# Scheduling around the entry to the seven-product blocks of the feed-forward: when the weight sums are started, a split of the high-part rounding, and the order of the last plain gate

A Trainium2 kernel in raw Bass, reviewed for correctness before it was run.

## The reference

~~~python
import math, functools
import jax, jax.numpy as jnp
from jax import lax
import numpy as np
D_MODEL = 1024
BATCH = 1
SEQ = 512
DEPTH = 2
CHUNK = 64
N_MIXERS = 4
HEAD_DIM = 64
ROT_DIM = HEAD_DIM // 4
ROPE_THETA = 500000.0
NORM_EPS = 1e-6
QBLK = 128
NEG_INF = -1e30
A_HEADS = D_MODEL // HEAD_DIM
A_KV_HEADS = 4
WINDOW = 128
WIN_CHUNKS = WINDOW // CHUNK
B_HEADS = D_MODEL // (2 * HEAD_DIM)
C_HEADS = D_MODEL // HEAD_DIM
C_LOOKBACK = 8
MAX_REL = 256
D_HEADS = D_MODEL // HEAD_DIM
D_KV_HEADS = 4
IDX_HEADS = 8
IDX_DIM = 64
TOPK_MAX = 256
D_FF = 2816
CONV_W = 3
A_IN = (A_HEADS + 2 * A_KV_HEADS) * HEAD_DIM
B_IN = 3 * B_HEADS * 2 * HEAD_DIM
C_IN = 3 * C_HEADS * HEAD_DIM
D_IN = (D_HEADS + 2 * D_KV_HEADS) * HEAD_DIM + IDX_HEADS * IDX_DIM + IDX_DIM + IDX_HEADS
kernel_name = 'hybrid_chunk_causal_interleaved_trunk'
def rms_norm(x, gain):
    xf = x.astype(jnp.float32)
    y = xf * lax.rsqrt(jnp.mean(xf * xf, axis=-1, keepdims=True) + NORM_EPS)
    return (y * gain.astype(jnp.float32)).astype(x.dtype)
def rope_tables(positions):
    inv_freq = jnp.power(ROPE_THETA, -jnp.arange(0, ROT_DIM, 2, dtype=jnp.float32) / ROT_DIM)
    ang = positions.astype(jnp.float32)[..., None] * inv_freq
    return jnp.cos(ang)[:, :, None, :], jnp.sin(ang)[:, :, None, :]
def apply_partial_rope(x, cos, sin):
    half = ROT_DIM // 2
    xr = x[..., :ROT_DIM].astype(jnp.float32)
    x1, x2 = xr[..., :half], xr[..., half:]
    rot = jnp.concatenate([x1 * cos - x2 * sin, x2 * cos + x1 * sin], axis=-1)
    return jnp.concatenate([rot.astype(x.dtype), x[..., ROT_DIM:]], axis=-1)
def chunk_band(x, n_chunks):
    nc = x.shape[0] // CHUNK
    xc = x.reshape((nc, CHUNK) + x.shape[1:])
    xp = jnp.pad(xc, [(n_chunks - 1, 0)] + [(0, 0)] * (xc.ndim - 1))
    idx = jnp.arange(nc)[:, None] + jnp.arange(n_chunks)[None, :]
    return xp[idx].reshape((nc, n_chunks * CHUNK) + x.shape[1:])
def band_valid(nc, n_chunks):
    src = jnp.arange(nc)[:, None] - (n_chunks - 1) + jnp.arange(n_chunks)[None, :]
    return jnp.repeat(src >= 0, CHUNK, axis=1)
def to_blocks(x):
    b, s = x.shape[:2]
    return jnp.moveaxis(x.reshape((b, s // QBLK, QBLK) + x.shape[2:]), 1, 0)
def from_blocks(y):
    nb, b, q = y.shape[:3]
    return jnp.moveaxis(y, 0, 1).reshape((b, nb * q) + y.shape[3:])
def sliding_sink_attention(h, w_in, sinks, w_out, cos, sin):
    b, s, _ = h.shape
    nc = s // CHUNK
    g = A_HEADS // A_KV_HEADS
    q, k, v = jnp.split(h @ w_in, [A_HEADS * HEAD_DIM, (A_HEADS + A_KV_HEADS) * HEAD_DIM], axis=-1)
    q = apply_partial_rope(q.reshape(b, s, A_HEADS, HEAD_DIM), cos, sin)
    k = apply_partial_rope(k.reshape(b, s, A_KV_HEADS, HEAD_DIM), cos, sin)
    v = v.reshape(b, s, A_KV_HEADS, HEAD_DIM)
    qc = q.reshape(b, nc, CHUNK, A_KV_HEADS, g, HEAD_DIM)
    band = functools.partial(chunk_band, n_chunks=WIN_CHUNKS)
    kb = jax.vmap(band)(k)
    vb = jax.vmap(band)(v)
    sc = jnp.einsum('bcqhgd,bckhd->bchgqk', qc, kb, preferred_element_type=jnp.float32) * HEAD_DIM ** -0.5
    valid = band_valid(nc, WIN_CHUNKS)[None, :, None, None, None, :]
    sc = jnp.where(valid, sc, NEG_INF)
    sink = jnp.broadcast_to(sinks.astype(jnp.float32).reshape(1, 1, A_KV_HEADS, g, 1, 1), sc.shape[:-1] + (1,))
    p = jax.nn.softmax(jnp.concatenate([sc, sink], axis=-1), axis=-1)[..., :-1]
    o = jnp.einsum('bchgqk,bckhd->bcqhgd', p.astype(v.dtype), vb)
    return o.reshape(b, s, A_HEADS * HEAD_DIM) @ w_out
def differential_attention(h, w_in, lam_q1, lam_k1, lam_q2, lam_k2, subln, w_out, cos, sin, lambda_init):
    b, s, _ = h.shape
    q, k, v = jnp.split(h @ w_in, 3, axis=-1)
    q = apply_partial_rope(q.reshape(b, s, B_HEADS * 2, HEAD_DIM), cos, sin).reshape(b, s, B_HEADS, 2, HEAD_DIM)
    k = apply_partial_rope(k.reshape(b, s, B_HEADS * 2, HEAD_DIM), cos, sin).reshape(b, s, B_HEADS, 2, HEAD_DIM)
    v = v.reshape(b, s, B_HEADS, 2 * HEAD_DIM)
    f32 = jnp.float32
    lam = (jnp.exp(jnp.sum(lam_q1.astype(f32) * lam_k1.astype(f32)))
           - jnp.exp(jnp.sum(lam_q2.astype(f32) * lam_k2.astype(f32))) + lambda_init)
    kchunk = jnp.arange(s) // CHUNK
    scale = HEAD_DIM ** -0.5
    def block(args):
        qb, n = args
        sc = jnp.einsum('bqhmd,bkhmd->bhmqk', qb, k, preferred_element_type=f32) * scale
        qchunk = (n * QBLK + jnp.arange(QBLK)) // CHUNK
        sc = jnp.where(kchunk[None, :] <= qchunk[:, None], sc, NEG_INF)
        p = jax.nn.softmax(sc, axis=-1)
        a = p[:, :, 0] - lam * p[:, :, 1]
        return jnp.einsum('bhqk,bkhe->bqhe', a.astype(v.dtype), v)
    o = from_blocks(lax.map(block, (to_blocks(q), jnp.arange(s // QBLK))))
    o = rms_norm(o, subln) * (1.0 - lambda_init)
    return o.reshape(b, s, B_HEADS * 2 * HEAD_DIM) @ w_out
def chunked_relpos_attention(h, w_in, rel_bias, w_out):
    b, s, _ = h.shape
    nc = s // CHUNK
    nband = C_LOOKBACK + 1
    q, k, v = [t.reshape(b, s, C_HEADS, HEAD_DIM) for t in jnp.split(h @ w_in, 3, axis=-1)]
    qpos = jnp.arange(CHUNK)[:, None]
    kpos = jnp.arange(nband * CHUNK)[None, :]
    rel = jnp.clip(C_LOOKBACK * CHUNK + qpos - kpos, -MAX_REL, MAX_REL) + MAX_REL
    bias = rel_bias.astype(jnp.float32)[:, rel]
    valid = band_valid(nc, nband)[:, None, None, :]
    scale = HEAD_DIM ** -0.5
    def one_sequence(args):
        qs, ks, vs = args
        qc = qs.reshape(nc, CHUNK, C_HEADS, HEAD_DIM)
        kb = chunk_band(ks, nband)
        vb = chunk_band(vs, nband)
        sc = jnp.einsum('cqhd,ckhd->chqk', qc, kb, preferred_element_type=jnp.float32) * scale + bias
        sc = jnp.where(valid, sc, NEG_INF)
        p = jax.nn.softmax(sc, axis=-1)
        o = jnp.einsum('chqk,ckhd->cqhd', p.astype(vs.dtype), vb)
        return o.reshape(s, C_HEADS * HEAD_DIM)
    o = lax.map(one_sequence, (q, k, v))
    return o @ w_out
def dsa_attention(h, w_in, idx_knorm, w_out, cos, sin):
    b, s, _ = h.shape
    g = D_HEADS // D_KV_HEADS
    topk = min(TOPK_MAX, s // 4)
    o1 = D_HEADS * HEAD_DIM
    o2 = o1 + D_KV_HEADS * HEAD_DIM
    o3 = o2 + D_KV_HEADS * HEAD_DIM
    o4 = o3 + IDX_HEADS * IDX_DIM
    o5 = o4 + IDX_DIM
    q, k, v, iq, ik, iw = jnp.split(h @ w_in, [o1, o2, o3, o4, o5], axis=-1)
    q = apply_partial_rope(q.reshape(b, s, D_HEADS, HEAD_DIM), cos, sin).reshape(b, s, D_KV_HEADS, g, HEAD_DIM)
    k = apply_partial_rope(k.reshape(b, s, D_KV_HEADS, HEAD_DIM), cos, sin)
    v = v.reshape(b, s, D_KV_HEADS, HEAD_DIM)
    iq = apply_partial_rope(iq.reshape(b, s, IDX_HEADS, IDX_DIM), cos, sin)
    ik = apply_partial_rope(rms_norm(ik, idx_knorm).reshape(b, s, 1, IDX_DIM), cos, sin)[:, :, 0]
    iw = iw.astype(jnp.float32) * IDX_HEADS ** -0.5
    kchunk = jnp.arange(s) // CHUNK
    gather = jax.vmap(lambda t, i: t[i])
    scale = HEAD_DIM ** -0.5
    def block(args):
        qb, iqb, iwb, n = args
        qchunk = (n * QBLK + jnp.arange(QBLK)) // CHUNK
        logits = jnp.einsum('bqhd,bkd->bqhk', iqb, ik, preferred_element_type=jnp.float32) * IDX_DIM ** -0.5
        score = jnp.einsum('bqh,bqhk->bqk', iwb, jax.nn.relu(logits))
        score = jnp.where(kchunk[None, None, :] <= qchunk[None, :, None], score, NEG_INF)
        _, sel = lax.top_k(score, topk)
        sel_valid = (sel // CHUNK) <= qchunk[None, :, None]
        ks = gather(k, sel)
        vs = gather(v, sel)
        sc = jnp.einsum('bqhgd,bqkhd->bhgqk', qb, ks, preferred_element_type=jnp.float32) * scale
        sc = jnp.where(sel_valid[:, None, None], sc, NEG_INF)
        p = jax.nn.softmax(sc, axis=-1)
        return jnp.einsum('bhgqk,bqkhd->bqhgd', p.astype(vs.dtype), vs)
    o = from_blocks(lax.map(block, (to_blocks(q), to_blocks(iq), to_blocks(iw), jnp.arange(s // QBLK))))
    return o.reshape(b, s, D_HEADS * HEAD_DIM) @ w_out
def conv_ffn(h, w_up, conv_w, conv_b, w_down):
    a, gate = jnp.split(h @ w_up, 2, axis=-1)
    a = lax.conv_general_dilated(a, conv_w[:, None, :], window_strides=(1,), padding=[(CONV_W - 1, 0)],
                                 dimension_numbers=('NWC', 'WIO', 'NWC'), feature_group_count=D_FF) + conv_b
    return (jax.nn.silu(a) * gate) @ w_down
def _n_layers_of(kind):
    return len(range(kind, DEPTH, N_MIXERS))
def setup_inputs(seed: int = 0) -> dict:
    key = jax.random.key(seed)
    ks = iter(jax.random.split(key, 32))
    f32 = jnp.float32
    def w(shape, fan_in):
        return jax.random.normal(next(ks), shape, f32) * fan_in ** -0.5
    def gain(shape):
        return 1.0 + 0.02 * jax.random.normal(next(ks), shape, f32)
    def small(shape, sc):
        return sc * jax.random.normal(next(ks), shape, f32)
    na, nb, nc, nd = (_n_layers_of(i) for i in range(N_MIXERS))
    x = jax.random.normal(next(ks), (BATCH, SEQ, D_MODEL), f32)
    offset = jax.random.randint(next(ks), (BATCH, 1), 0, 4096, dtype=jnp.int32)
    positions = (offset + jnp.arange(SEQ, dtype=jnp.int32)[None, :]).astype(jnp.int32)
    return {
        'x': x,
        'positions': positions,
        'attn_norm': gain((DEPTH, D_MODEL)),
        'ffn_norm': gain((DEPTH, D_MODEL)),
        'ffn_w_up': w((DEPTH, D_MODEL, 2 * D_FF), D_MODEL),
        'ffn_conv_w': w((DEPTH, CONV_W, D_FF), CONV_W),
        'ffn_conv_b': small((DEPTH, D_FF), 0.02),
        'ffn_w_down': w((DEPTH, D_FF, D_MODEL), D_FF),
        'a_w_in': w((na, D_MODEL, A_IN), D_MODEL),
        'a_sinks': small((na, A_HEADS), 0.5),
        'a_w_out': w((na, A_HEADS * HEAD_DIM, D_MODEL), A_HEADS * HEAD_DIM),
        'b_w_in': w((nb, D_MODEL, B_IN), D_MODEL),
        'b_lam_q1': small((nb, HEAD_DIM), 0.1),
        'b_lam_k1': small((nb, HEAD_DIM), 0.1),
        'b_lam_q2': small((nb, HEAD_DIM), 0.1),
        'b_lam_k2': small((nb, HEAD_DIM), 0.1),
        'b_subln': gain((nb, 2 * HEAD_DIM)),
        'b_w_out': w((nb, B_HEADS * 2 * HEAD_DIM, D_MODEL), B_HEADS * 2 * HEAD_DIM),
        'c_w_in': w((nc, D_MODEL, C_IN), D_MODEL),
        'c_rel_bias': small((nc, C_HEADS, 2 * MAX_REL + 1), 0.1),
        'c_w_out': w((nc, C_HEADS * HEAD_DIM, D_MODEL), C_HEADS * HEAD_DIM),
        'd_w_in': w((nd, D_MODEL, D_IN), D_MODEL),
        'd_idx_knorm': gain((nd, IDX_DIM)),
        'd_w_out': w((nd, D_HEADS * HEAD_DIM, D_MODEL), D_HEADS * HEAD_DIM),
        'final_norm': gain((D_MODEL,)),
    }
def reference(x, positions, attn_norm, ffn_norm, ffn_w_up, ffn_conv_w, ffn_conv_b, ffn_w_down,
              a_w_in, a_sinks, a_w_out, b_w_in, b_lam_q1, b_lam_k1, b_lam_q2, b_lam_k2, b_subln, b_w_out,
              c_w_in, c_rel_bias, c_w_out, d_w_in, d_idx_knorm, d_w_out, final_norm):
    cos, sin = rope_tables(positions)
    for i in range(DEPTH):
        j, kind = divmod(i, N_MIXERS)
        h = rms_norm(x, attn_norm[i])
        if kind == 0:
            y = sliding_sink_attention(h, a_w_in[j], a_sinks[j], a_w_out[j], cos, sin)
        elif kind == 1:
            lambda_init = 0.8 - 0.6 * math.exp(-0.3 * i)
            y = differential_attention(h, b_w_in[j], b_lam_q1[j], b_lam_k1[j], b_lam_q2[j], b_lam_k2[j],
                                       b_subln[j], b_w_out[j], cos, sin, lambda_init)
        elif kind == 2:
            y = chunked_relpos_attention(h, c_w_in[j], c_rel_bias[j], c_w_out[j])
        else:
            y = dsa_attention(h, d_w_in[j], d_idx_knorm[j], d_w_out[j], cos, sin)
        x = x + y
        x = x + conv_ffn(rms_norm(x, ffn_norm[i]), ffn_w_up[i], ffn_conv_w[i], ffn_conv_b[i], ffn_w_down[i])
    return rms_norm(x, final_norm)
_drawn_inputs = setup_inputs
def setup_inputs(seed=0):
    import zlib
    import numpy as np
    out = dict(_drawn_inputs(seed))
    spreads = {}
    factors = {'attn_norm': 2.726,
     'ffn_conv_b': 3.625,
     'a_sinks': 64.0,
     'b_lam_q2': 190.151,
     'b_subln': 49.122,
     'final_norm': 23.215}
    for name, (base, spread) in spreads.items():
        noise = np.random.default_rng([zlib.crc32(name.encode()), seed]).standard_normal(out[name].shape)
        drawn = base * np.exp(spread * noise) if base else spread * noise
        out[name] = __import__('jax').numpy.asarray(drawn.astype(out[name].dtype))
    for name, factor in factors.items():
        out[name] = (out[name] * factor).astype(out[name].dtype)
    return out
~~~

## The kernel before

This version passed the check below.

Parts that the change does not touch are left out, as marked.

~~~python
from contextlib import ExitStack
from itertools import chain
import math
import concourse.bass as bass
from concourse import mybir
P = 128
T = 512
NT = T // P
D = 1024
KC = D // P
HD = 64
UW = 384
F = 2816
FB = F // P
CONVW = 3
EPS = 1e-6
NEG = -1e30
SCALE = HD ** -0.5
THETA, ROT = 500000.0, HD // 4
HALF = ROT // 2
LAMBDA_INIT = 0.8 - 0.6 * math.exp(-0.3 * 1)
TWO_PI_PARTS = (6.28125, 0.0019350051879882812, 3.019916050561733e-07)
ROUND = 12582912.0
PI_BELOW = 3.1415925
UA, UB = 4, 8
FIRST_BACK = 3
OUT_BLOCKS = ((3, 3), (0, 3), (6, 2))
OUT_SLOT = (0, 1, 1)
OB = len(OUT_BLOCKS)
PHASES = {}
_first = _parts = 0
_landed = (0, 0)
PLAIN = (14, 6)
# ... lines 34 to 43 left out
ORDER = list(PHASES)
R_CONVW, R_CONVB, R_ATTN, R_FFN, R_SUBLN, R_ALL = 0, 66, 88, 96, 104, 105
CONSTS = 1 + HALF + 2
TURNED = 2
HK = KC // 2
HT = T // 2
QC = HK * P
HALF_D = D // 2
OPERANDS = ("B11", "B21", "B22", "T3", "T2", "T1", "T4")
NEGATED = ("T1", "T2")
SUM_COLS = 1024
ALU = mybir.AluOpType
ACT = mybir.ActivationFunctionType
AX = mybir.AxisListType
# ... lines 58 to 77 left out
def trunk(nc, x, positions, attn_norm, ffn_norm, ffn_w_up, ffn_conv_w, ffn_conv_b, ffn_w_down,
# ... lines 79 to 81 left out
    with ctx:
        def sb(name, shape, dt=F32, stack=ctx):
            return stack.enter_context(nc.sbuf_tensor(name, shape, dt))
        def sem(name):
            return ctx.enter_context(nc.semaphore(name))
# ... lines 87 to 173 left out
        w_sums = [nc.dram_tensor(f"w_sums{l}", (4 * HALF_D, (FB - PLAIN[l]) * P), F32) for l in range(2)]
# ... lines 175 to 187 left out
        SOURCE = {"B11": (0, 0), "B12": (0, 1), "B21": (1, 0), "B22": (1, 1),
# ... lines 189 to 195 left out
        ps = ctx.enter_context(nc.psum_tensor("ps", [P, 8, T], F32))
        PJ, TB, OBK = (0, 1), 6, 7
        OUT_BANKS = (3, 2, 5, 0, 1, TB, 4, OBK)
        LAST_MS = 4
        SQUARES_AT = (0, 3)
        OUT_AHEAD = (6, 7)
# ... lines 202 to 308 left out
        dve_self = sem("dve_self")
        def first_x(kc, t=None):
            if t is None:
                return ps[:, 4 + kc // 2, (kc % 2) * 2 * P:(kc % 2 + 1) * 2 * P]
# ... lines 313 to 342 left out
        def keys_by_parity(ap):
            return ap.rearrange("p (par t k) -> p t par k", par=2, t=NT)
        def shifted(kept, tensor, u, half):
            rows = slice(half * HD, (half + 1) * HD)
            return (kept[rows, 1, 0:(NT - 1) * P].rearrange("p (t d) -> p t d", t=NT - 1),
# ... lines 348 to 353 left out
        def n_blocks(ph):
            return PHASES[ph][1]
        def landed(ph, s, turn):
            if ph[:2] == "up" and turn >= PLAIN[int(ph[2])] // 2:
                plain = PLAIN[int(ph[2])] // 2
# ... lines 359 to 368 left out
        def y_sum(t, h):
            return x_tok[:, t, h * T:(h + 1) * T] if t < TURNED else ps[:, 2 * t + h, :]
        def part_done(ph, i, c=None):
            n = parts(ph)
            return i * n + (PHASES[ph][6] + (n if c is None else c + 1))
# ... lines 374 to 382 left out
        QFILLS = {"A": 3, "B": 2}
        FILL0 = {"A": 0, "B": UA * 3}
        NORM = {"A": 0, "F0": 1, "B": 2, "F1": 3}
        PHASE = {"A": "attnA", "B": "attnB"}
        LAST = {"A": UA - 1, "B": UB - 1}
        def fill_no(kind, u, c):
            return u * QFILLS[kind] + (FILL0[kind] + c + 1)
        def tile_no(kind, u, t):
            return u * NT + (NT * UNIT0[kind] + t + 1)
        def nth(l, f):
            return f + ((FB - PLAIN[0] if l else 0) - PLAIN[l] + 1)
        def is_block(f, *blocks):
            return isinstance(f, int) and f in blocks
        def classical(l, f):
# ... lines 397 to 415 left out
        def _(sp):
# ... lines 417 to 429 left out
            def load(ph, s, turn, wait):
# ... lines 431 to 433 left out
                elif wait == "before" and ph[:4] == "down":
                    sp.wait_ge(wlo_done, 2 * nth(layer(ph), FB - 2 + s))
                elif wait == "before":
                    q = ORDER[ORDER.index(ph) - 1]
# ... lines 438 to 440 left out
                elif ph[:3] == "out":
# ... lines 442 to 445 left out
                    sp.dma_start(rv, wv[:, :, bass.ds(dc0 * P, n * P)])\
                      .then_inc(raw_landed[s], 16)
                elif ph[:2] == "up":
                    wv = ffn_w_up[int(ph[2])].rearrange("(k p) n -> p k n", p=P)
                    rv = raw[:, s, 0:cols(ph)].rearrange("p (k g n) -> p k g n", k=KC, g=2)
                    for g in range(2):
                        sp.dma_start(rv[:, :, g, :], wv[:, :, bass.ds(i * P + g * F, P)])\
                          .then_inc(raw_landed[s], 16)
                else:
                    wv = ffn_w_down[int(ph[4])].rearrange("(f p) n -> p f n", p=P)
                    sp.dma_start(raw[:, s, 0:D], wv[:, bass.ds(i, 1), :])\
                      .then_inc(raw_landed[s], 16)
            def load_fourth(l, f):
                if not is_block(f, PLAIN[l]):
                    sp.wait_ge(s4lo_done, nth(l, f) - 1)
                elif l:
                    sp.wait_ge(s4lo_done, FB - PLAIN[0])
# ... lines 463 to 468 left out
            def load_seven(l, s, f):
# ... lines 470 to 472 left out
                else:
                    sp.wait_ge(wlo_done, nth(l, f) * 2 - 4)
                wv = ffn_w_up[l].rearrange("(k p) n -> p k n", p=P)
                sv = w_sums[l].rearrange("(q k p) n -> p (q k) n", p=P, k=HK)
                rv = raw[:, s, :].rearrange("p (k n) -> p k n", n=P)
                sp.dma_start(rv[:, 0:HK, :], wv[:, HK:KC, bass.ds(f * P + F, P)]).then_inc(raw_landed[s], 16)
                sp.dma_start(rv[:, HK:HK + KC, :], wv[:, :, bass.ds(f * P, P)]).then_inc(raw_landed[s], 16)
                sp.dma_start(rv[:, HK + KC:, :], sv[:, 0:3 * HK, bass.ds(f * P - PLAIN[l] * P, P)])\
                  .then_inc(raw_landed[s], 16)
                if is_block(f, PLAIN[l]):
                    load_fourth(l, f)
# ... lines 484 to 511 left out
            for ph in ORDER:
# ... lines 513 to 515 left out
                if ph == "down1":
                    sp.wait_ge(products_done, nth(1, FB - 1))
                    sp.dma_start(gain_end.rearrange("p a b -> p (a b)"), final_norm.partition_broadcast(P))\
                      .then_inc(gain_end_landed, 16)
# ... lines 520 to 539 left out
            for b in (*range(2 * NT - 2), 2 * NT - 1, 2 * NT - 2):
                if b == 2 * NT - 2:
                    sp.wait_ge(y_out_act, 1)
                else:
                    sp.wait_ge(y_out, min(b + 1, 2 * NT - 1))
                at = slice(b % 2 * half, (b % 2 + 1) * half)
                sp.dma_start(ov[:, b // 2, at], x_tok[:, b // 2, at]).then_inc(stored, 16)
            sp.wait_ge(stored, 16 * 2 * NT)
        @block.gpsimd
        def _(pool):
            pool.memset(ident[:, :], 0.0).then_inc(const_done, 1)
            pool.wait_ge(const_done, 1)
            pool.affine_select(out=ident[:, :], in_=ident[:, :], compare_op=ALU.not_equal, fill=1.0,
                               base=0, pattern=[[-1, P]], channel_multiplier=1).then_inc(ident_done, 1)
            for i in range(HALF):
                pool.memset(invf[:, i:i + 1], inv_freq(i)).then_inc(const_done, 1)
            pool.memset(ones_d, 1.0 / D).then_inc(const_done, 1)
            pool.memset(eps[:, :], EPS).then_inc(const_done, 1)
            pool.wait_ge(const_done, CONSTS)
            for tensor in (kz_hi, kz_lo):
                for e in range(2):
                    pool.memset(tensor[(1 - e) * HD:(2 - e) * HD, e, :].bitcast(F32), 0.0).then_inc(kz_done, 1)
            def weight_sums(l, rows, c, done):
                wv, sums = ffn_w_up[l], w_sums[l]
                a, gate = PLAIN[l] * P + c, PLAIN[l] * P + c + F
                def part(half, at):
                    return wv[half * HALF_D + rows:half * HALF_D + rows + P, at:at + SUM_COLS]
                s1, s3, s2, s4 = (sums[q * HALF_D + rows:q * HALF_D + rows + P, c:c + SUM_COLS] for q in range(4))
                pool.dma_start(s1, part(1, gate)).then_inc(sum_landed, 16)
                pool.dma_start(s3, part(0, a)).then_inc(sum_landed, 16)
                pool.dma_start(s2, part(0, a)).then_inc(sum_landed, 16)
                pool.dma_start(s4, part(1, a)).then_inc(sum_landed, 16)
                pool.wait_ge(sum_landed, done + 4 * 16)
                pool.dma_start(s1, part(0, gate), accum_op=ALU.add, max_dma_last_dim=4 * SUM_COLS).then_inc(sum_landed, 16)
                pool.dma_start(s3, part(0, gate), accum_op=ALU.add, max_dma_last_dim=4 * SUM_COLS).then_inc(sum_landed, 16)
                pool.wait_ge(sum_landed, done + 6 * 16)
                pool.dma_start(s2, s1, accum_op=ALU.add, max_dma_last_dim=4 * SUM_COLS).then_inc(sum_landed, 16)
                pool.wait_ge(sum_landed, done + 7 * 16)
                pool.dma_start(s4, s2, accum_op=ALU.add, max_dma_last_dim=4 * SUM_COLS).then_inc(sum_landed, 16)
                pool.wait_ge(sum_landed, done + 8 * 16)
            done = 0
            for l in range(2):
                for c in range(0, (FB - PLAIN[l]) * P, SUM_COLS):
                    for rows in range(0, HALF_D, P):
                        weight_sums(l, rows, c, done)
                        done += 8 * 16
        @block.tensor
        def _(pe):
            def hi_lo(out_, a_hi, a_lo, b_hi, b_lo, start, stop):
                pe.matmul(out_, a_lo, b_hi, start=start, stop=False)
                pe.matmul(out_, a_hi, b_lo, start=False, stop=False)
                return pe.matmul(out_, a_hi, b_hi, start=False, stop=stop)
            pe.wait_ge(ident_done, 1)
            def keep_running(k):
                for _ in range(k):
                    pe.transpose(ps[:, 3, 0:P], ident[:, :], ident[:, :])
            keep_running(12)
            pe.wait_ge(pos_done, 1)
            pe.transpose(ps[:, 0, 0:NT], pos_f[:, :], ident[0:NT, 0:NT]).then_inc(posT_tr, 1)
            pe.wait_ge(gain_landed, 16)
            pe.transpose(ps[:, 1, 0:KC], grow[:, :], ident[0:KC, 0:KC]).then_inc(posT_tr, 1)
            for half in range(2):
                for t in range(2):
                    pe.wait_ge((x_landed if half else x_first)[t], 16)
                for kc in range(half * KC // 2, (half + 1) * KC // 2):
                    for t in range(2):
                        ins = pe.transpose(first_x(kc, t), x_tok[:, t, kc * P:(kc + 1) * P], ident[:, :])
                    ins.then_inc(x_tr0, 1)
                if half == 0:
                    keep_running(12)
            pe.wait_ge(const_done, CONSTS)
# ... lines 611 to 657 left out
            def first_pair():
# ... lines 659 to 661 left out
                for kc in range(KC):
                    if kc % 2 == 0:
                        pe.wait_ge(lo_done, part_done("attnA", 0, kc // 2))
                    pe.wait_ge(hlo_done0, kc + 1)
                    for t in range(2):
# ... lines 667 to 1009 left out
            def up_pair(l, r, is_first, is_last=False):
                ph, norm = f"up{l}", NORM["F0"] if l == 0 else NORM["F1"]
                for s in range(2):
                    pe.wait_ge(lo_done, part_done(ph, r * 2 + s))
                    if not is_first:
                        pe.wait_ge(u_done, r * 2 + (FB * l + s - 1))
                    wh = w_hi[:, s, 0:cols(ph)].rearrange("p (k g n) -> p k g n", k=KC, g=2)
                    wl = w_lo[:, s, 0:cols(ph)].rearrange("p (k g n) -> p k g n", k=KC, g=2)
# ... lines 1018 to 1032 left out
                    ins.then_inc(up_done, 1)
            def product(l, f, bank, half, w_high, w_low, o):
                if is_block(f, PLAIN[l]):
                    pe.wait_ge(oplo_done, len(OPERANDS) * l + OPERANDS.index(o) + 1)
# ... lines 1037 to 1042 left out
            def seven_products(l, s, f):
                pe.wait_ge(wlo_done, nth(l, f) * 2)
                if is_block(f, PLAIN[l] + 1):
                    pe.wait_ge(u_done, FB * l + PLAIN[l])
                elif not is_block(f, PLAIN[l]):
                    pe.wait_ge(c12_done, nth(l, f) - 2)
                at = 4 - 4 * s
                def part(n):
# ... lines 1051 to 1056 left out
                product(l, f, at + 2, 0, *part(0), "T4")
                pe.wait_ge(s4lo_done, nth(l, f))
                product(l, f, at + 3, 0, s4_hi[:, :], s4_lo[:, :], "B22").then_inc(products_done, 1)
            def down_pair(l, r, is_first, is_last):
# ... lines 1061 to 1069 left out
                for s, bank in order:
# ... lines 1071 to 1077 left out
                    if is_first and s == 0 and bank in (0, KC // 2):
                        pe.wait_ge(c12_done, nth(l, FB - 1 if bank == 0 else FB - 2))
                    c = slice(dc * P, (dc + 1) * P)
                    ins = hi_lo(ps[:, bank, :], w_hi[:, s, c], w_lo[:, s, c],
# ... lines 1082 to 1092 left out
            def down_tok_pair(r, is_first, is_last):
# ... lines 1094 to 1103 left out
                if is_first:
                    pe.wait_ge(c12_done, nth(1, FB - 2))
                    seed(2)
                    seed(3)
                begun = set()
                for s, t, h in order:
# ... lines 1110 to 1114 left out
                    if is_first and s == 0 and t == 0 and h == 0:
                        pe.wait_ge(c12_done, nth(1, FB - 1))
                    tok = slice(t * P, (t + 1) * P)
                    c = slice(h * T, (h + 1) * T)
# ... lines 1119 to 1155 left out
        def _(act):
            def high(ph, s, turn, used=None, c=0, wait=None):
                if c >= parts(ph):
                    return
# ... lines 1160 to 1162 left out
                if used is not None and first:
                    wait_used(act, *used)
                if first if wait is None else wait:
                    act.wait_ge(raw_landed[s], landed(ph, s, turn) if isinstance(turn, int)
                                else turn * (16 * PHASES[ph][3]) + landed(ph, s, 0))
                act.activation(w_hi[:, s, at], raw[:, s, at], ACT.Copy).then_inc(hi_done, 1)
            def high_after(ph, b, c=0):
                if ph[:3] == "out":
# ... lines 1171 to 1179 left out
            def gained(norm, dc, gain):
                act.wait_ge(x_ready, KC * norm + dc + 1)
                j = turned(dc) if norm == NORM["B"] else dc
                act.activation(h_hi[:, j, :], xT[:, j, :], ACT.Copy, scale=gain).then_inc(hhi_done, 1)
            def square(norm, dc):
                if KC * (norm - 1) + dc >= 2:
# ... lines 1186 to 1194 left out
            def take(kind, u, s, t):
# ... lines 1196 to 1206 left out
                dst, src = values(kind, v_hi, s, t, b)
                act.activation(dst, src, ACT.Copy, scale=scale).then_inc(proj_out, 1)
            def high_qk(kind, u, c):
                act.wait_ge(tr_done, fill_no(kind, u, c))
# ... lines 1211 to 1221 left out
                ins.then_inc(thi_done, 1)
            def shift_v(u, half):
                act.wait_ge(proj_out, NT * (u + 1))
                if u:
                    act.wait_ge(pv_done, NT * u)
                dst, src = shifted(pt_hi, v_hi, u, half)
                act.activation(dst, src.bitcast(F32), ACT.Copy).then_inc(vhi2_done, 1)
            def high_p(kind, u, t):
                act.wait_ge(ptr_done, tile_no(kind, u, t))
                if kind == "B" and t == 0 and u:
                    act.wait_ge(pv_done, tile_no("B", u - 1, NT - 1))
                act.activation(*probs(kind, pt_hi if kind == "A" else pb_hi, t), ACT.Copy).then_inc(phi_done, 1)
            def exps_a(u, t):
                act.wait_ge(nb_done, NT * u + t + 1)
# ... lines 1236 to 1277 left out
            def high0(c):
                if c < 2:
                    act.wait_ge(half_landed if c else quarter_landed, 16 * 3)
                high("attnA", 0, 0, None, c, wait=(c == 2))
            for kc in range(0, KC, 2):
                gained0(0, kc)
# ... lines 1284 to 1303 left out
            for c in range(4):
                high("attnA", 1, 0, None, c, wait=(c == 0))
            for t in range(2, NT):
                take("A", 0, 0, t)
# ... lines 1308 to 1401 left out
            def after_out(l):
# ... lines 1403 to 1412 left out
                act.wait_ge(ss_done, KC * norm)
                act.activation(ss_hi[:, :], ssacc[:, :], ACT.Copy).then_inc(sshi_done, 1)
                rsqrt(norm, rstd[:, :], ps[:, TB, :])
            def high_u(l, s, f):
                if is_block(f, 0):
                    act.wait_ge(first_bank, nth(l, FB - 1))
                act.wait_ge(u_done, f + (FB * l + 1))
                act.activation(u_hi[:, s, :], u_all[:, bass.ds(f, 1), :], ACT.Copy).then_inc(uhi_done, 1)
            def silu(l, s, f):
                act.wait_ge(conv_done, f + (FB * l + 1))
                act.activation(gated[:, s, :], conv[:, s, :], ACT.Silu).then_inc(silu_done, 1)
            def op_high(l, o):
                if o[0] == "T":
                    act.wait_ge(t_sum, 4 * l + 4)
                    n = ("T3", "T2", "T1", "T4").index(o)
                    if n == 3:
                        act.wait_ge(up_done, classical(l, PLAIN[l] - 1))
                    else:
                        act.wait_ge(h_left, 3 * l + n + 1)
                else:
                    act.wait_ge(hn_done, KC * (l + 1))
                act.activation(op_hi[o], op_source(o), ACT.Copy, scale=-1.0 if o in NEGATED else 1.0)\
                   .then_inc(ophi_done, 1)
            def seven_high(l, s, f):
                if is_block(f, PLAIN[l], PLAIN[l] + 1):
                    act.wait_ge(up_done, classical(l, f - 2))
                    act.wait_ge(raw_landed[s], landed(f"up{l}", s, (f - s) // 2))
                else:
                    act.wait_ge(products_done, nth(l, f) - 2)
                    act.wait_ge(raw_landed[s], landed(f"up{l}", s, (f - s) // 2) if isinstance(f, int)
                                else f * 24 + (landed(f"up{l}", s, PLAIN[l] // 2) - 24 * (PLAIN[l] + s)))
                act.activation(w_hi[:, s, :], raw[:, s, :], ACT.Copy).then_inc(whi_done, 1)
            def fourth_high(l, f):
                act.wait_ge(s4_landed, nth(l, f) * 16)
                if is_block(f, PLAIN[l]):
                    act.wait_ge(u_done, FB * l + PLAIN[l])
                else:
                    act.wait_ge(products_done, nth(l, f) - 1)
                act.activation(s4_hi[:, :], s4_raw[:, :], ACT.Copy).then_inc(s4hi_done, 1)
            def m1_from(l, s, f):
                act.wait_ge(first_bank, nth(l, f))
                if is_block(f, PLAIN[l]):
                    act.wait_ge(u_done, FB * l + PLAIN[l])
                else:
                    act.wait_ge(c12_done, nth(l, f) - 1)
                act.activation(m1_kept, ps[:, 4 - 4 * s, 0:HT], ACT.Copy).then_inc(m1_out, 1)
            def first_tap(l, f):
                act.wait_ge(c12_done, nth(l, f))
                act.wait_ge(u_done, f + FB * l)
                act.activation(conv[:, 0, :], normed[:, 0, :], ACT.Identity,
                               bias=vecT[:, l, bass.ds(f + R_CONVB, 1)],
                               scale=vecT[:, l, bass.ds(f + (R_CONVW + 2 * FB), 1)]).then_inc(c0_done, 1)
            def silu_in_place(l, f):
                act.wait_ge(conv_done, f + (FB * l + 1))
                act.activation(conv[:, 0, :], conv[:, 0, :], ACT.Silu).then_inc(silu_done, 1)
            def down_high(l, s):
                act.wait_ge(products_done, nth(l, FB - 2 + s))
                for c in in_turn(f"down{l}"):
                    high(f"down{l}", s, 0, None, c)
            def feed_forward(l):
                up, down = f"up{l}", f"down{l}"
# ... lines 1474 to 1478 left out
                if p > 6:
                    with act.Fori(0, p // 2 - 3) as r:
                        for s in range(2):
                            high(up, s, r + 1, (up, r * 2 + s))
                            silu(l, s, r * 2 + s)
                block(p - 6, 0)
                block(p - 5, 1)
                op_high(l, "B11")
                block(p - 4, 0)
                op_high(l, "B21")
                op_high(l, "B22")
                block(p - 3, 1)
                seven_high(l, 0, p)
                silu(l, 0, p - 2)
                op_high(l, "T3")
                op_high(l, "T2")
                op_high(l, "T1")
                op_high(l, "T4")
                seven_high(l, 1, p + 1)
                silu(l, 1, p - 1)
                fourth_high(l, p)
                m1_from(l, 0, p)
                def seven(s, f):
                    fourth_high(l, f)
                    seven_high(l, 1 - s, f + 1)
                    first_tap(l, f - 1)
                    m1_from(l, s, f)
                    silu_in_place(l, f - 1)
                seven(1, p + 1)
                seven(0, p + 2)
                with act.Fori(p // 2 + 1, FB // 2 - 1) as r:
                    for f in range(1, 3):
                        seven(f % 2, r * 2 + f)
                fourth_high(l, FB - 1)
                down_high(l, 0)
                first_tap(l, FB - 2)
                m1_from(l, 1, FB - 1)
                high_u(l, 0, 0)
                high_u(l, 1, 1)
                silu_in_place(l, FB - 2)
# ... lines 1519 to 1523 left out
                with act.Fori(0, FB // 2 - 1) as r:
                    for s in range(2):
                        wait_used(act, down, r * 2 + s)
                        high_u(l, s, r * 2 + (s + 2))
                        for c in in_turn(down):
                            high(down, s, r + 1, None, c)
                if l == 1:
                    return
                for dc in range(KC):
                    j = turned(dc)
                    gained(NORM["B"], dc, vecT[:, 1, R_ATTN + j:R_ATTN + j + 1])
                    if dc < 2:
                        high("attnB", 0, 0, None, 2 + dc, wait=(dc == 0))
                    elif dc < 4:
                        high("attnB", 0, 0, (down, FB - 2), dc - 2, wait=False)
# ... lines 1539 to 1548 left out
            def high_square(u):
                act.wait_ge(osq_done, u + 1)
                act.activation(osq_hi[:, :], sq[:, 0, :], ACT.Copy).then_inc(osqhi_done, 1)
            def log_head(u):
                act.wait_ge(oms_done, u + 1)
# ... lines 1554 to 1559 left out
            def high_out_b(u):
                act.wait_ge(otmp_done, u + 1)
                act.activation(ot_hi[:, bass.ds(u, 1), :], htmp[:, 0, :], ACT.Copy).then_inc(ohi_done, 1)
            def unit_b(u):
                high_after("attnB", u, 2)
# ... lines 1565 to 1658 left out
        def _(dve):
# ... lines 1660 to 1715 left out
            def low_qk(kind, u, c):
# ... lines 1717 to 1731 left out
                ins.then_inc(tlo_done, 1)
            def shift_v(u, half):
                dve.wait_ge(vlo_done, NT * (u + 1))
                if u:
# ... lines 1736 to 1976 left out
            unit_a_last(UA - 1)
            def add_to_stream(norm, done, n, banks, gain, weights):
                late = KC + 1 if norm == NORM["B"] else 2 if gain else 1
                for dc in range(KC + late):
                    if dc < KC:
                        dve.wait_ge(done, n + dc + 1)
                        j = turned(dc) if norm == NORM["B"] else dc
                        dve.tensor_tensor(xT[:, j, :], xT[:, j, :], ps[:, banks[dc], :],
# ... lines 1985 to 1992 left out
                def weights(dc):
                    ph = ("outA", "outB")[l]
                    if 1 <= dc < 3:
                        low_after(ph, 1, 2 * dc - 2)
                        low_after(ph, 1, 2 * dc - 1)
                    elif dc == 4:
                        low_after(ph, 0)
                    elif dc == KC + 1:
                        low_after(ph, 2)
                add_to_stream(NORM["F0"] if l == 0 else NORM["F1"], oproj_done, KC * l, OUT_BANKS,
                              (l, R_FFN), weights)
                dve.wait_ge(sshi_done, l + 1)
                dve.tensor_tensor(ss_lo[:, :], ssacc[:, :], ss_hi[:, :].bitcast(F32), ALU.subtract)\
                   .then_inc(sslo_done, 1)
            def low_u(l, s, f):
                dve.wait_ge(uhi_done, f + (FB * l + 1))
                dve.tensor_tensor(u_lo[:, s, :], u_all[:, bass.ds(f, 1), :].rearrange("p a b -> p (a b)"),
                                  u_hi[:, s, :].bitcast(F32), ALU.subtract).then_inc(ulo_done, 1)
            def gate(l, s, f):
                def w(row):
                    return vecT[:, l, bass.ds(f + row, 1)]
                a, c = normed[:, s, :], conv[:, s, :]
                dve.wait_ge(up_done, classical(l, f))
                own.link(dve.tensor_tensor(a, ps[:, 2 * s, :], rstd[:, :], ALU.mult))
                own.link(dve.tensor_scalar(c, a, w(R_CONVW + 2 * FB), w(R_CONVB), ALU.mult, ALU.add))
                own.link(dve.scalar_tensor_tensor(out=c[:, 1:], in0=a[:, 0:T - 1], scalar=w(R_CONVW + FB),
                                                  in1=c[:, 1:], op0=ALU.mult, op1=ALU.add))
                dve.scalar_tensor_tensor(out=c[:, 2:], in0=a[:, 0:T - 2], scalar=w(R_CONVW),
                                         in1=c[:, 2:], op0=ALU.mult, op1=ALU.add).then_inc(conv_done, 1)
                dve.wait_ge(conv_done, f + (FB * l + 1))
                own.link(dve.tensor_tensor(a, ps[:, 2 * s + 1, :], rstd[:, :], ALU.mult))
                dve.wait_ge(silu_done, f + (FB * l + 1))
                dve.tensor_tensor(u_all[:, bass.ds(f, 1), :].rearrange("p a b -> p (a b)"), gated[:, s, :],
                                  a, ALU.mult).then_inc(u_done, 1)
            def turn_x(n):
                for k in range(2 * n, 2 * n + 2):
                    a, c = slice(k // 4 * 32, k // 4 * 32 + 32), slice(k % 4 * 32, k % 4 * 32 + 32)
                    dve.transpose(out=x_turn[c, 0:TURNED, :, a], in_=xT_tiles[a, 0:TURNED, :, c])\
                       .then_inc(x_turned, 1)
            def normed_h(l, chunks):
                for kc in chunks:
                    dve.scalar_tensor_tensor(out=hn[:, kc, :], in0=xT[:, kc, :],
                                             scalar=vecT[:, l, R_FFN + kc:R_FFN + kc + 1], in1=rstd[:, :],
                                             op0=ALU.mult, op1=ALU.mult).then_inc(hn_done, 1)
            def t_source(l, n, o, plus, minus):
                if n == 0:
                    dve.wait_ge(oplo_done, len(OPERANDS) * l + 3)
                else:
                    dve.wait_ge(t_sum, 4 * l + n)
                dve.tensor_tensor(op_source(o), op_source(plus), op_source(minus), ALU.subtract).then_inc(t_sum, 1)
            def op_low(l, o):
                dve.wait_ge(ophi_done, len(OPERANDS) * l + OPERANDS.index(o) + 1)
                if o[0] == "T":
                    n = ("T3", "T2", "T1", "T4").index(o)
                    if n == 3:
                        dve.wait_ge(up_done, classical(l, PLAIN[l] - 1))
                    else:
                        dve.wait_ge(h_left, 3 * l + n + 1)
                dve.scalar_tensor_tensor(out=op_lo[o], in0=op_source(o), scalar=-1.0 if o in NEGATED else 1.0,
                                         in1=op_hi[o].bitcast(F32), op0=ALU.mult, op1=ALU.subtract)\
                   .then_inc(oplo_done, 1)
            def seven_low(l, s, f, half):
                n = 3 * QC
                at = slice(half * n, (half + 1) * n)
                dve.wait_ge(whi_done, nth(l, f))
                dve.tensor_tensor(w_lo[:, s, at], raw[:, s, at], w_hi[:, s, at].bitcast(F32), ALU.subtract)\
                   .then_inc(wlo_done, 1)
            def fourth_low(l, f):
                dve.wait_ge(s4hi_done, nth(l, f))
                dve.tensor_tensor(s4_lo[:, :], s4_raw[:, :], s4_hi[:, :].bitcast(F32), ALU.subtract)\
                   .then_inc(s4lo_done, 1)
            def outputs(l, s, f):
                at = 4 - 4 * s
                dve.wait_ge(products_done, nth(l, f))
                dve.wait_ge(m1_out, nth(l, f))
                own.link(dve.tensor_tensor(normed_parts[:, 0:4:3, :], halves(ps[:, at + 1, :]),
                                           m1_kept.unsqueeze(1).broadcast_to((P, 2, HT)), ALU.add))
                own.link(dve.tensor_tensor(m1_kept, ps[:, at, HT:T], u2_kept, ALU.add))
                dve.tensor_tensor(halves(gated[:, 0, :]), halves(ps[:, at + 2, :]),
                                  m1_kept.unsqueeze(1).broadcast_to((P, 2, HT)), ALU.add).then_inc(c22_done, 1)
                own.link(dve.tensor_tensor(u2_kept, ps[:, at + 3, 0:HT], u2_kept, ALU.add))
                dve.tensor_tensor(normed[:, 0, HT:T], ps[:, at + 2, HT:T], u2_kept, ALU.add).then_inc(c12_done, 1)
            def taps(l, f):
                def w(row):
                    return vecT[:, l, bass.ds(f + row, 1)]
                a, c = normed[:, 0, :], conv[:, 0, :]
                dve.wait_ge(c0_done, nth(l, f))
                own.link(dve.scalar_tensor_tensor(out=c[:, 1:], in0=a[:, 0:T - 1], scalar=w(R_CONVW + FB),
                                                  in1=c[:, 1:], op0=ALU.mult, op1=ALU.add))
                dve.scalar_tensor_tensor(out=c[:, 2:], in0=a[:, 0:T - 2], scalar=w(R_CONVW),
                                         in1=c[:, 2:], op0=ALU.mult, op1=ALU.add).then_inc(conv_done, 1)
            def gated_u(l, f):
                dve.wait_ge(c22_done, nth(l, f))
                dve.wait_ge(silu_done, f + (FB * l + 1))
                dve.scalar_tensor_tensor(out=u_all[:, bass.ds(f, 1), :].rearrange("p a b -> p (a b)"),
                                         in0=gated[:, 0, :], scalar=-1.0, in1=conv[:, 0, :], op0=ALU.mult,
                                         op1=ALU.mult).then_inc(u_done, 1)
            def down_low(l, s):
                for c in in_turn(f"down{l}"):
                    low_w(f"down{l}", s, s, c)
            def feed_forward(l):
# ... lines 2094 to 2096 left out
                if p > 6:
                    with dve.Fori(0, p // 2 - 3) as r:
                        own.enter(r, 8)
                        for s in range(2):
                            gate(l, s, r * 2 + s)
                            low_w(up, s, r * 2 + (s + 2))
                    own.leave(p // 2 - 3)
                gate(l, 0, p - 6)
                low_w(up, 0, p - 4)
                normed_h(l, range(HK))
                gate(l, 1, p - 5)
                low_w(up, 1, p - 3)
                normed_h(l, range(HK, KC))
                op_low(l, "B11")
                gate(l, 0, p - 4)
                low_w(up, 0, p - 2)
                op_low(l, "B21")
                op_low(l, "B22")
                t_source(l, 0, "T1", "B12", "B11")
                gate(l, 1, p - 3)
                low_w(up, 1, p - 1)
                t_source(l, 1, "T3", "B22", "B12")
                t_source(l, 2, "T2", "B22", "T1")
                t_source(l, 3, "T4", "T2", "B21")
                gate(l, 0, p - 2)
                seven_low(l, 0, p, 0)
                seven_low(l, 0, p, 1)
                op_low(l, "T3")
                op_low(l, "T2")
                op_low(l, "T1")
                op_low(l, "T4")
                gate(l, 1, p - 1)
                fourth_low(l, p)
                seven_low(l, 1, p + 1, 0)
                seven_low(l, 1, p + 1, 1)
                def seven(s, f):
                    outputs(l, 1 - s, f - 1)
                    fourth_low(l, f)
                    seven_low(l, 1 - s, f + 1, 0)
                    taps(l, f - 1)
                    seven_low(l, 1 - s, f + 1, 1)
                    gated_u(l, f - 1)
                seven(1, p + 1)
                seven(0, p + 2)
                with dve.Fori(p // 2 + 1, FB // 2 - 1) as r:
                    own.enter(r, 8, p // 2 + 1)
                    for f in range(1, 3):
                        seven(f % 2, r * 2 + f)
                own.leave(FB // 2 - 1)
                outputs(l, 0, FB - 2)
# ... lines 2147 to 2306 left out
_INS = ["x", "positions", "attn_norm", "ffn_norm", "ffn_w_up", "ffn_conv_w", "ffn_conv_b", "ffn_w_down",
        "a_w_in", "a_sinks", "a_w_out", "b_w_in", "b_lam_q1", "b_lam_k1", "b_lam_q2", "b_lam_k2",
        "b_subln", "b_w_out", "final_norm"]
def kernel(**inputs):
# ... lines 2311 to 2316 left out
    for name in _INS:
        a = _np.ascontiguousarray(inputs[name])
        arrays[f"in_{name}"] = a
        args.append(nc.dram_tensor(f"in_{name}", a.shape, _mybir.dt.from_np(a.dtype),
                                   kind="ExternalInput").ap())
    args.append(nc.dram_tensor("out_0", (1, T, D), _mybir.dt.float32, kind="ExternalOutput").ap())
# ... lines 2323 to 2326 left out
~~~

## The change

The change starts the Pool engine's DRAM weight sums later. It ties them to given weight loads, so that they compete less with urgent loads at the start and around `up0` and `down0`. The high-part copy of a seven-product block is cut into two halves, so the low-part subtraction can start on the first half. At the hand-over from plain to seven-product blocks, the last `silu` and the fourth sum's rounding slip between those halves. The last operand's low part moves into the last gate, where the Vector engine would otherwise wait for the Silu.

~~~diff
--- before.py
+++ after.py
@@ -576,14 +576,20 @@
                 pool.dma_start(s2, s1, accum_op=ALU.add, max_dma_last_dim=4 * SUM_COLS).then_inc(sum_landed, 16)
                 pool.wait_ge(sum_landed, done + 7 * 16)
                 pool.dma_start(s4, s2, accum_op=ALU.add, max_dma_last_dim=4 * SUM_COLS).then_inc(sum_landed, 16)
                 pool.wait_ge(sum_landed, done + 8 * 16)
+            def after_load(ph, i):
+                pool.wait_ge(raw_landed[i % 2], landed(ph, i % 2, i // 2))
             done = 0
             for l in range(2):
-                for c in range(0, (FB - PLAIN[l]) * P, SUM_COLS):
-                    for rows in range(0, HALF_D, P):
-                        weight_sums(l, rows, c, done)
-                        done += 8 * 16
+                rounds = [(rows, c) for c in range(0, (FB - PLAIN[l]) * P, SUM_COLS) for rows in range(0, HALF_D, P)]
+                for n, (rows, c) in enumerate(rounds):
+                    if n == 0:
+                        after_load("attnA", 3) if l == 0 else after_load("down0", 5)
+                    elif l == 0 and n == 3:
+                        after_load("up0", 3)
+                    weight_sums(l, rows, c, done)
+                    done += 8 * 16
         @block.tensor
         def _(pe):
             def hi_lo(out_, a_hi, a_lo, b_hi, b_lo, start, stop):
                 pe.matmul(out_, a_lo, b_hi, start=start, stop=False)
@@ -1432,21 +1438,29 @@
                 else:
                     act.wait_ge(hn_done, KC * (l + 1))
                 act.activation(op_hi[o], op_source(o), ACT.Copy, scale=-1.0 if o in NEGATED else 1.0)\
                    .then_inc(ophi_done, 1)
-            def seven_high(l, s, f):
+            def seven_high(l, s, f, half=None):
+                n = 3 * QC
+                if half is None:
+                    seven_high(l, s, f, 0)
+                    seven_high(l, s, f, 1)
+                    return
+                if half:
+                    act.activation(w_hi[:, s, n:], raw[:, s, n:], ACT.Copy).then_inc(whi_done, 1)
+                    return
                 if is_block(f, PLAIN[l], PLAIN[l] + 1):
                     act.wait_ge(up_done, classical(l, f - 2))
                     act.wait_ge(raw_landed[s], landed(f"up{l}", s, (f - s) // 2))
                 else:
                     act.wait_ge(products_done, nth(l, f) - 2)
                     act.wait_ge(raw_landed[s], landed(f"up{l}", s, (f - s) // 2) if isinstance(f, int)
                                 else f * 24 + (landed(f"up{l}", s, PLAIN[l] // 2) - 24 * (PLAIN[l] + s)))
-                act.activation(w_hi[:, s, :], raw[:, s, :], ACT.Copy).then_inc(whi_done, 1)
+                act.activation(w_hi[:, s, 0:n], raw[:, s, 0:n], ACT.Copy).then_inc(whi_done, 1)
             def fourth_high(l, f):
                 act.wait_ge(s4_landed, nth(l, f) * 16)
                 if is_block(f, PLAIN[l]):
-                    act.wait_ge(u_done, FB * l + PLAIN[l])
+                    act.wait_ge(silu_done, FB * l + PLAIN[l])
                 else:
                     act.wait_ge(products_done, nth(l, f) - 1)
                 act.activation(s4_hi[:, :], s4_raw[:, :], ACT.Copy).then_inc(s4hi_done, 1)
             def m1_from(l, s, f):
@@ -1493,11 +1507,12 @@
                 op_high(l, "T3")
                 op_high(l, "T2")
                 op_high(l, "T1")
                 op_high(l, "T4")
-                seven_high(l, 1, p + 1)
+                seven_high(l, 1, p + 1, 0)
                 silu(l, 1, p - 1)
                 fourth_high(l, p)
+                seven_high(l, 1, p + 1, 1)
                 m1_from(l, 0, p)
                 def seven(s, f):
                     fourth_high(l, f)
                     seven_high(l, 1 - s, f + 1)
@@ -2007,9 +2022,9 @@
             def low_u(l, s, f):
                 dve.wait_ge(uhi_done, f + (FB * l + 1))
                 dve.tensor_tensor(u_lo[:, s, :], u_all[:, bass.ds(f, 1), :].rearrange("p a b -> p (a b)"),
                                   u_hi[:, s, :].bitcast(F32), ALU.subtract).then_inc(ulo_done, 1)
-            def gate(l, s, f):
+            def gate(l, s, f, between=None):
                 def w(row):
                     return vecT[:, l, bass.ds(f + row, 1)]
                 a, c = normed[:, s, :], conv[:, s, :]
                 dve.wait_ge(up_done, classical(l, f))
@@ -2018,8 +2033,10 @@
                 own.link(dve.scalar_tensor_tensor(out=c[:, 1:], in0=a[:, 0:T - 1], scalar=w(R_CONVW + FB),
                                                   in1=c[:, 1:], op0=ALU.mult, op1=ALU.add))
                 dve.scalar_tensor_tensor(out=c[:, 2:], in0=a[:, 0:T - 2], scalar=w(R_CONVW),
                                          in1=c[:, 2:], op0=ALU.mult, op1=ALU.add).then_inc(conv_done, 1)
+                if between is not None:
+                    between()
                 dve.wait_ge(conv_done, f + (FB * l + 1))
                 own.link(dve.tensor_tensor(a, ps[:, 2 * s + 1, :], rstd[:, :], ALU.mult))
                 dve.wait_ge(silu_done, f + (FB * l + 1))
                 dve.tensor_tensor(u_all[:, bass.ds(f, 1), :].rearrange("p a b -> p (a b)"), gated[:, s, :],
@@ -2053,13 +2070,15 @@
                    .then_inc(oplo_done, 1)
             def seven_low(l, s, f, half):
                 n = 3 * QC
                 at = slice(half * n, (half + 1) * n)
-                dve.wait_ge(whi_done, nth(l, f))
+                dve.wait_ge(whi_done, nth(l, f) * 2 - (1 - half))
                 dve.tensor_tensor(w_lo[:, s, at], raw[:, s, at], w_hi[:, s, at].bitcast(F32), ALU.subtract)\
                    .then_inc(wlo_done, 1)
             def fourth_low(l, f):
                 dve.wait_ge(s4hi_done, nth(l, f))
+                if is_block(f, PLAIN[l]):
+                    dve.wait_ge(u_done, FB * l + PLAIN[l])
                 dve.tensor_tensor(s4_lo[:, :], s4_raw[:, :], s4_hi[:, :].bitcast(F32), ALU.subtract)\
                    .then_inc(s4lo_done, 1)
             def outputs(l, s, f):
                 at = 4 - 4 * s
@@ -2123,10 +2142,9 @@
                 seven_low(l, 0, p, 1)
                 op_low(l, "T3")
                 op_low(l, "T2")
                 op_low(l, "T1")
-                op_low(l, "T4")
-                gate(l, 1, p - 1)
+                gate(l, 1, p - 1, lambda: op_low(l, "T4"))
                 fourth_low(l, p)
                 seven_low(l, 1, p + 1, 0)
                 seven_low(l, 1, p + 1, 1)
                 def seven(s, f):
~~~

## The check

The check is the build for the chip, then a run in the instruction-level simulator with its race detector on. The run must end, and the outputs must be finite and agree with the reference within bounds. The ways it can end:

A. it passes
B. a data race: two accesses to the same memory (SBUF, PSUM or DRAM) that nothing orders, a PSUM bank conflict among them
C. a semaphore race: a wait that different increments can meet, or an increment or clear that is not ordered with a wait and can change what the wait sees
D. deadlock or hang: instructions wait on each other for ever, whether the build finds the cycle, the simulator stops, or the run times out
E. NaN or inf turns up in an output or on the way
F. wrong values: finite, but they differ from the reference by more than the check allows
G. a read of memory that was never written or still holds another tile's data, or an access out of bounds
H. the build refuses the kernel: no space, an operand or instruction that the hardware rules do not allow, or a check of the builder such as low-precision accumulation
I. the chip stops the program with an error

## The review, before the run

**Split of `seven_high` and `whi_done`.** Each block now gives two increments. `seven_low` waits for `nth(l, f) * 2 - (1 - half)`.
- Layer 0, f=14: nth=1, so the waits are 1 and 2. f=15: the waits are 3 and 4.
- Layer 1, f=6: nth = 6+8-6+1 = 9, so the waits are 17 and 18. Layer 0 gave 8 blocks × 2 = 16, which matches.
- At the hand-over, ACT issues both halves of p, then half 0 of p+1, `silu`, `fourth_high`, and half 1 of p+1. The increments keep block order.
- Every loop trip calls the unsplit form, which issues half 0 and then half 1.

Half 1 has no waits of its own. It follows half 0 on the same engine, and half 0 waited for all of the raw data and for PE to leave `w_hi[s]`. The width is 24·128 = 3072 = 6·QC, so `0:n` and `n:` with n=1536 match the slices of `seven_low`. `wlo_done` still counts two per block. The SP wait `nth(l, f) * 2 - 4` and the PE wait `nth(l, f) * 2` therefore stay right, and `raw` is reloaded only after both halves are read. All visible waits on `whi_done` are converted.

**`fourth_high` with a weaker wait.** This place deserves the least trust. It used to wait for `u_done` at p and now waits for `silu_done, FB * l + PLAIN[l]`. The count is right, because `silu(l, 1, p - 1)` brings it to FB·l+p just before. Safety depends on what `s4_hi` shares, and that declaration is not shown.
- `normed_parts[:, 0:4:3, :]` in `outputs` writes parts 0 and 3, and `u2_kept` is read as kept state afterwards. That suggests `normed[:, 1]` holds `u2_kept` and `m1_kept`, and `m1_from` still waits for `u_done`.
- The remaining free slots are `conv[:, 1]` and `gated[:, 1]`. If `s4_hi` is the `conv` slot, its last reader is the Silu and the new wait is enough.
- `s4_lo` would then be `gated[:, 1]`, which the gate's last multiply reads. `fourth_low` gained `dve.wait_ge(u_done, FB * l + PLAIN[l])` for exactly that.
- Were the two swapped, ACT would overwrite `gated[:, 1]` before DVE reads it. The added wait speaks against that.

PE waits for `s4lo_done`, so it still inherits `u_done` through DVE.

**`op_low(l, "T4")` inside the gate.** It waits for `ophi_done` 7. ACT gives that before `silu(l, 1, p - 1)`, with no need of the last gate's `conv_done`, so there is no cycle. `oplo_done` order still matches `OPERANDS`. The T4 operand outlived the whole gate before, so it does not share the slots that the gate writes. `conv_done` now precedes the T4 low part. The ACT work this frees writes `gated[:, 1]`, `w_hi` and `s4_hi`, and none of them shows a sign of holding T4's source. The `own.link` count in the loops is unchanged, because `between` is used only outside them.

**`seven_low` and `outputs`.** PE's reads of `w_lo` for f-2 are closed by half 0's `products_done` or `up_done` wait. `outputs(l, 0, p)` rewrites `normed` and `gated[:, 0]` only after `m1_out`, which follows `u_done`.

**Pool waits.** `after_load` gives slot 1 turn 1 for `attnA` and `up0`, and slot 1 turn 2 for `down0`; all are block indices that exist. Each slot's next load waits for the previous one to be consumed, so only the named load completes the count. Later increments can only push it higher, which a `wait_ge` tolerates. Layer 0 has 4 rounds, so n=3 is the last, held until `up0` block 3. The sums are first needed by the load of block 14. Layer 1's sums wait for `down0` block 5 and feed `up1` block 6. SP reaches each trigger before the load that needs the sums. The hidden SP lines would break this if they waited for the sums before `up0` starts. `sum_landed` arithmetic is unchanged.

**Numerics, bounds, build.** The values computed are the same, and the halves cover what was covered before. The wait expressions have the forms already used with loop variables.

Chances: A 0.83, B 0.07, C 0.03, D 0.03, E 0.005, F 0.01, G 0.005, H 0.015, I 0.005.

Forecast: A

## The result

The version passed the check. It also gave the right result on a Trainium2 chip.

## An earlier try

An earlier version of this change failed with a data race:

~~~text
RaceCondition: Single-core race (core 0)
WRITE(s4_lo) without proper synchronization with prior op READ(gated) which is DVE instruction #433, but this WRITE is only synchronized with DVE instructions through #432.
Prior Instruction I-7823 : DVE TensorTensor wait:S[silu_done]>=14 out=[dt.float32@u_all_set+6656:[[11264, 128], [1, 512]]] in=[dt.float32@gated_set+512:[[1024, 128], [1, 512]], dt.float32@normed_set+512:[[1024, 128], [1, 512]]] op=AluOpType.mult  update:S[u_done]++1
Current Instruction I-7825 : DVE TensorTensor wait:S[s4hi_done]>=1 out=[dt.float32r@s4_lo_set:[[512, 128], [1, 512]]] in=[dt.float32@s4_raw_set:[[512, 128], [1, 512]], dt.float32@s4_hi_set:[[512, 128], [1, 512]]] op=AluOpType.subtract  update:S[s4lo_done]++1
~~~

From that version to this one:

~~~diff
--- before.py
+++ after.py
@@ -2070,18 +2070,20 @@
                    .then_inc(oplo_done, 1)
             def seven_low(l, s, f, half):
                 n = 3 * QC
                 at = slice(half * n, (half + 1) * n)
                 dve.wait_ge(whi_done, nth(l, f) * 2 - (1 - half))
                 dve.tensor_tensor(w_lo[:, s, at], raw[:, s, at], w_hi[:, s, at].bitcast(F32), ALU.subtract)\
                    .then_inc(wlo_done, 1)
             def fourth_low(l, f):
                 dve.wait_ge(s4hi_done, nth(l, f))
+                if is_block(f, PLAIN[l]):
+                    dve.wait_ge(u_done, FB * l + PLAIN[l])
                 dve.tensor_tensor(s4_lo[:, :], s4_raw[:, :], s4_hi[:, :].bitcast(F32), ALU.subtract)\
                    .then_inc(s4lo_done, 1)
             def outputs(l, s, f):
                 at = 4 - 4 * s
                 dve.wait_ge(products_done, nth(l, f))
                 dve.wait_ge(m1_out, nth(l, f))
                 own.link(dve.tensor_tensor(normed_parts[:, 0:4:3, :], halves(ps[:, at + 1, :]),
                                            m1_kept.unsqueeze(1).broadcast_to((P, 2, HT)), ALU.add))
                 own.link(dve.tensor_tensor(m1_kept, ps[:, at, HT:T], u2_kept, ALU.add))
~~~

## Which parts matter

Each of these was run through the same check:

- the change without its part at lines 1448 to 1500 (from `act.wait_ge(u_done, FB * l + PLAIN[l])`) of the kernel before: passed the check
- the change without its part at lines 2022 to 2057 (from `dve.wait_ge(conv_done, f + (FB * l + 1))`) of the kernel before: failed with a data race ("RaceCondition: Single-core race (core 0) / READ(w_hi) without proper synchronization with prior op WRITE(w_hi) which is Activation instruction #316, but this READ is only synchronized with Activation instructions through #315. / Prior Instruction I-5941 : ACT Activation out=[dt.float32r@w_hi_set+4608:[[6144, 128], [1, 1536]]] in=[dt.float32@raw_set+4608:[[6144, 128], [1, 1536]], 0, 1, 0] func=ActivationFunctionType.Copy  update:S[whi_done]++1")

## Why

**`s4_lo` and the last gate.** Before the change, `fourth_high` at f = p waited with `act.wait_ge(u_done, FB * l + PLAIN[l])`. So `s4hi_done` also told the Vector engine that its own gate multiply had finished. The change lets ACT go at `act.wait_ge(silu_done, FB * l + PLAIN[l])`, and then `s4hi_done` vouches for the Silu and what came before it, but no longer for that multiply.

The earlier try shows the cost. Its message names `WRITE(s4_lo)` against `READ(gated)`, and the read is at `gated_set+512`, which is `gated[:, 1]`. The output offset 6656 = 13 · 512 makes it the gate of f = 13 in layer 0, the last plain block. Both instructions run on DVE, one after the other, and program order did not satisfy the detector.

The added `dve.wait_ge(u_done, FB * l + PLAIN[l])` in `fourth_low` closes this. The count is 14 in layer 0 and 28 in layer 1, which is the increment of that very multiply.

**`s4_hi` under the weaker wait.** ACT may now write `s4_hi` before the gate's multiply. The pass shows that the detector found no unordered access to that memory in the run. The declaration is left out. The earlier message puts `s4_lo` over `gated[:, 1]`; that `s4_hi` lies over `conv[:, 1]` stays an inference.

The run without the part at lines 1448 to 1500 keeps the `u_done` wait and the old ACT order, and passes. That part is therefore a matter of schedule, and the extra wait in `fourth_low` is merely redundant without it.

**Two increments per block on `whi_done`.** The new wait is `dve.wait_ge(whi_done, nth(l, f) * 2 - (1 - half))`. In layer 0 this gives 1 and 2 for f = 14, then 3 and 4 for f = 15. Layer 1 starts at nth = 9 with 17 and 18, after the 16 increments of layer 0's eight blocks.

The run without lines 2022 to 2057 puts back the single count and races on `w_hi_set+4608`. With rows of 6144 and slots of 3072, that is slot 1, second half.

The place follows from the code. For block p, DVE has already waited for `silu(l, 0, p - 2)`, which ACT issues after both halves of p, so the low count is hidden there. For block p+1, ACT's order is half 0, `silu`, `fourth_high`, half 1. DVE's last knowledge of ACT is `s4hi_done`, and the old wait of 2 for f = 15 adds nothing. The message agrees: the write is #316 and the synchronisation reaches #315.

**`op_low(l, "T4")` inside the gate.** On ACT, `op_high(l, "T4")` stands before the first half of p+1 and before `silu(l, 1, p - 1)`. On DVE, `between()` stands after the `conv_done` increment. The wait on `ophi_done` thus looks to work that does not need this gate, and `silu` already has its `conv_done`. Placing the call inside the gate but ahead of the `conv_done` increment was not run.

**Pool.** Layer 0 has four rounds and layer 1 has eight. `after_load` only delays them; the order within a round still rests on the `sum_landed` waits, which are unchanged.

**Not settled.** The Pool waits were never left out on their own. By its line range, the failing run also drops the `between()` call, so that T4's low part would never be issued; the race was reported first and the effect of that loss was not seen. No timing is shown, so whether the new schedule is faster is open.

## On a chip

The result states that this version gave the right result on a Trainium2 chip, so a correct run there is shown. A simulator pass leaves real timing open, including whether the delayed weight sums help. The DMA page says an accumulating DMA loses a write that lands between its read and its write of the same bytes; here, by the code, only the `sum_landed` waits keep each accumulate of a round behind the round's earlier writes of the bytes it reads; the accumulates into `s1` and `s3` may run together, on different bytes.

## The review in hindsight

The forecast was right. The deciding step was "`s4_lo` would then be `gated[:, 1]`, which the gate's last multiply reads", together with the point that "`fourth_low` gained `dve.wait_ge(u_done, FB * l + PLAIN[l])` for exactly that". The earlier try's message names that same pair, at `gated_set+512`. The place named as deserving the least trust is where that try broke.

The `whi_done` count was worked out with numbers for both layers, and the run with the old count confirms that it is needed.

One real gap remains. The review counted the waits for all blocks alike and did not say where the count alone carries the order. At block p, `silu_done` already covers both halves. At block p+1, `silu` and `fourth_high` stand between the halves, and nothing but the new count orders the second half. From block p+2 on it is the first half that rests on the count among the printed waits: `fourth_low` reaches back to a `fourth_high` that ACT issues before that half, while `c0_done` in `taps` covers the second. The printed ACT and DVE sequences were enough to see this.

## What to carry to other kernels

When a wait is weakened on one engine, list every later instruction that was ordered only through it, including instructions of another engine against that engine's own earlier reads; see that each such instruction is covered again, by its own wait, by one that it inherits or by an explicit drain. When one instruction is split into two increments, convert every wait and look for each half that no other semaphore covers, for example where other work was moved between the halves, because elsewhere an unrelated semaphore can hide a count that is too low. Scratch that shares memory with another buffer needs the order of both names checked.
